# A change to a kernel

A Trainium2 kernel in Tile. Each change is traced through the code before it is run; then its result is given, and at the end why.

## The inputs

From the reference program:

~~~python
D_MODEL = 1024
BATCH = 1
SEQ = 512
DEPTH = 1
CHUNK = 64
CONV_CH = D_MODEL
CONV_WIDTH = 31
SG_WIDTH = D_MODEL
SG_HEADS = 8
SG_HEAD_DIM = SG_WIDTH // SG_HEADS
SG_BLOCK = 128
N_GROUPS = 4
EXPERTS_PER_GROUP = 8
N_EXPERTS = N_GROUPS * EXPERTS_PER_GROUP
TOP_K = 2
D_EXPERT = D_MODEL // 2
EXPERT_BLOCK = 256
IN_COLS = 2 * CONV_CH + 2 * SG_WIDTH + 2 * D_MODEL
EPS = 1e-6
DEPTH_2 = 2
N_META = 16
MIX_WIDTH = D_MODEL
ATTN_WIDTH = MIX_WIDTH // 2
CONV_WIDTH_2 = MIX_WIDTH - ATTN_WIDTH
HEAD_DIM = 64
N_Q_HEADS = ATTN_WIDTH // HEAD_DIM
N_KV_HEADS = 2
GROUP = N_Q_HEADS // N_KV_HEADS
KV_WIDTH = N_KV_HEADS * HEAD_DIM
CONV_GROUPS = 8
CONV_K = 3
WINDOW = 128
BLOCK = 128
LEAD_PAD = BLOCK - N_META
ROPE_THETA = 500000.0
ROT_DIM = HEAD_DIM // 4
D_FF = 4 * D_MODEL
IN_WIDTH = ATTN_WIDTH + 2 * KV_WIDTH + 3 * CONV_WIDTH_2
_drawn_inputs = setup_inputs
def setup_inputs(seed=0):
    out = dict(first_inputs(seed))
    for name, value in second_inputs(seed + 1).items():
        if name != "x":
            out[name + "_2"] = value
    return out
def setup_inputs(seed=0):
    import zlib
    import numpy as np
    out = dict(_drawn_inputs(seed))
    spreads = {}
    factors = {'sg_ln_g': 8.712,
     'b_sg': 18.482,
     'b_router_group': 50.854,
     'b_router_expert': 31.675,
     'sinks_2': 8.0,
     'conv_b': 3.312,
     'conv_ln_g': 5.864,
     'conv_ln_b': 6.898,
     'b_conv_out': 2.813,
     'sg_ln_b': 23.046,
     'b_sg_out': 3.339,
     'b_out': 3.79,
     'norm_ffn_g': 5.009}
    for name, (base, spread) in spreads.items():
        noise = np.random.default_rng([zlib.crc32(name.encode()), seed]).standard_normal(out[name].shape)
        drawn = base * np.exp(spread * noise) if base else spread * noise
        out[name] = __import__('jax').numpy.asarray(drawn.astype(out[name].dtype))
    for name, factor in factors.items():
        out[name] = (out[name] * factor).astype(out[name].dtype)
    return out
~~~

## The kernel

This version passes the check below. Parts that the changes do not touch are left out, as marked.

~~~python
from collections import deque
from contextlib import ExitStack
import numpy as np
import concourse.bacc as _bacc
import concourse.bass as bass
import concourse.tile as tile
from concourse import mybir
from concourse.bass import ds
from concourse.bass_utils import run_bass_kernel_spmd
F32 = mybir.dt.float32
F32R = mybir.dt.float32r
BF16 = mybir.dt.bfloat16
# ... lines 13 to 15 left out
AX = mybir.AxisListType
PSUM = bass.MemoryType.PSUM
D = 1024
KC = 8
T = 512
# ... lines 21 to 23 left out
UNIT = 1024
NE = 32
NSTAT = 2
NHEAVY = 6
KEY = 1024
NLIGHT = 8
EARLY = 3
# ... lines 31 to 39 stand in the diff
CKS = 39
PARTS = 5
COMB = 18
CWAIT = 3
GWAIT = 2
# ... lines 45 to 51 stand in the diff
        "end": (4, 8, 10, 15, 18, 21, 1, 4, 5),
    },
    {
        "conv": (7, 14, 15, 15, 24, 24, 1, 4, 5), "mlp": (4, 8, 11, 11, 18, 20, 1, 4, 5),
# ... lines 56 to 58 left out
SLOTS = (
    {
        "norm": 40, "rows": 49, "rest": 50, "keys": 54, "q0": 59, "q1": 59, "vrows": 61, "q2": 65, "q3": 70,
# ... lines 62 to 69 left out
    {
        "norm": 40, "rows": 50, "rest": 54, "keys": 52, "q0": 55, "q1": 62, "vrows": 58, "q2": 63, "q3": 68,
# ... lines 72 to 79 left out
WARM1 = 10
# ... lines 81 to 84 left out
        self.at, n = {}, 0
# ... lines 86 to 89 left out
C1 = Cols([
    ("g_mix", 8), ("b_a1", 8), ("b_a2", 8), ("b_u", 8), ("b_ga", 8), ("b_gb", 8),
    ("conv_b", 8), ("cln_g", 8), ("cln_b", 8), ("b_co", 8), ("b_so", 8), ("b_out", 8),
    ("g_ffn", 8), ("g_fin", 8), ("g_sg", 8), ("conv_w", 8 * TAPS),
# ... lines 94 to 100 stand in the diff
    def __init__(self, nc, raw, parts, ahead):
        self.nc, self.raw, self.parts, self.ahead = nc, raw, parts, ahead
        self.todo, self.ready, self.split = deque(), deque(), 0
        self.late, self.loaded, self.lag = deque(), deque(), False
        self.n, self.spare = 0, {}
    def plan(self, *sources):
        self.todo.extend((s, True) for s in sources)
    def plan_raw(self, *sources):
        self.todo.extend((s, False) for s in sources)
    def _emit(self):
        nc = self.nc
        self.load(1)
        w, cut = self.loaded.popleft()
        if not cut:
            self.ready.append((w, None))
            return
        hi = self.parts.tile([128, UNIT], F32R, tag="whi", name="whi")
        lo = self.parts.tile([128, UNIT], F32R, tag="wlo", name="wlo")
# ... lines 119 to 124 left out
    def lower(self):
        while self.late:
            lo, w, hi = self.late.popleft()
            self.nc.vector.tensor_tensor(lo, w, hi.bitcast(F32), op=ALU.subtract)
    def begin(self, n, parts):
        src, m = [self.todo.popleft()[0] for _ in range(n)], UNIT // parts
        w = [self.raw.tile([128, UNIT], F32, tag="raw", name="raw") for _ in range(n)]
        for _ in range(n):
            self.ready.append((self.parts.tile([128, UNIT], F32R, tag="whi", name="whi"),
                               self.parts.tile([128, UNIT], F32R, tag="wlo", name="wlo")))
            self.split += 1
        pieces = [(i, slice(j * m, j * m + m)) for j in range(parts) for i in range(n)]
        self.cuts = deque((w[i], self.ready[i], s) for i, s in pieces)
        return [lambda i=i, s=s: self.nc.sync.dma_start(w[i][:, s], src[i][:, s]) for i, s in pieces]
    def cut(self, n):
        for _ in range(n):
            w, (hi, lo), s = self.cuts.popleft()
            self.nc.scalar.activation(hi[:, s], w[:, s], AF.Copy)
            self.nc.vector.tensor_tensor(lo[:, s], w[:, s], hi[:, s].bitcast(F32), op=ALU.subtract)
    def load(self, n):
        while self.todo and len(self.loaded) < n:
            src, cut = self.todo.popleft()
# ... lines 147 to 158 stand in the diff
        if u[1] is not None:
            self.split -= 1
        return u
    def prefetch(self, n):
        while (self.todo or self.loaded) and (not self.ready or self.split < n and len(self.ready) - self.split < 6):
            self._emit()
class Kernel:
    def __init__(self, tc, a, dbg=None):
        self.tc, self.nc, self.a, self.dbg = tc, tc.nc, a, dbg or {}
        self.bg = deque()
    def run_bg(self, n):
        while n > 0 and self.bg:
            n -= self.bg.popleft()()
    def split(self, hi, lo, src):
        self.nc.scalar.activation(hi, src, AF.Copy)
        self.nc.vector.tensor_tensor(lo, src, hi.bitcast(F32), op=ALU.subtract)
    def mm3(self, out, whi, wlo, xhi, xlo, first, last):
        mm = self.nc.tensor.matmul
        mm(out, whi, xhi, start=first, stop=False)
        mm(out, whi, xlo, start=False, stop=False)
        mm(out, wlo, xhi, start=False, stop=last)
    def dense(self, ps, x, w=None, ks=range(KC)):
# ... lines 181 to 184 left out
    def mm3x(self, out, shi, slo, whi, wlo, first, last):
        mm = self.nc.tensor.matmul
        mm(out, shi, whi, start=first, stop=False)
        mm(out, shi, wlo, start=False, stop=False)
        mm(out, slo, whi, start=False, stop=last)
# ... lines 190 to 211 left out
        self.nc.tensor.matmul(ps, self.ones, diag, start=True, stop=True)
    def consts(self, pool):
# ... lines 214 to 216 left out
        self.ones = pool.tile([128, 128], F32, name="ones")
# ... lines 218 to 231 left out
    def cst(self, name, n=None):
        o, w = CS.at[name]
        return self.cs[:, o:o + (n or w)]
    def col(self, name, i):
        o, _ = C1.at[name]
        return self.c1[:, o + i:o + i + 1]
    TT = [(i * 128, 128) for i in range(NT)]
    def chunk(self, name, dt=F32):
        return self.ck.tile([128, T], dt, tag="ck", bufs=CKS, name=name)
    def bank(self, name, shape=(128, T)):
        return self.ps.tile(list(shape), F32, tag="bank", bufs=8, name=name)
    def block1(self, x1):
        nc, tc, a, ws = self.nc, self.tc, self.a, self.ws
        chunk, bank, col = self.chunk, self.bank, self.col
        tt, ts, stt, act = nc.vector.tensor_tensor, nc.vector.tensor_scalar, nc.vector.scalar_tensor_tensor, nc.scalar.activation
        mm = nc.tensor.matmul
        bg, lanes, due, state = deque(), deque(), [], {"credit": 0.0}
# ... lines 249 to 270 left out
        held = []
# ... lines 272 to 279 left out
        def later(steps, f):
            due.append([steps, f])
# ... lines 282 to 287 left out
        def products(ps, x, ahead=4):
# ... lines 289 to 295 left out
        with ExitStack() as es:
            rp = es.enter_context(tc.tile_pool(name="rp1", bufs=1, side="right", reuse_waits="tile"))
            def tmp(name, dt=F32):
                return rp.tile([128, T], dt, tag="tmp", bufs=5, name=name)
            def small(name):
                return rp.tile([128, NT], F32, tag="small", bufs=4, name=name)
# ... lines 302 to 310 left out
            xg, xn, sq, acc = [], [], [], tmp("acc")
# ... lines 312 to 338 left out
                act(rp.tile([128, 1], F32, name="early"), self.eps, AF.Sigmoid)
# ... lines 340 to 350 left out
            rows = {}
# ... lines 352 to 355 left out
            def padded(name):
                return rp.tile([128, T + ypad], F32, tag="A", bufs=KC, name=name)
# ... lines 358 to 392 left out
            def sum_sq():
                spend(0.6)
                first = sqs.popleft() if "acc" not in state else state["acc"]
# ... lines 396 to 431 left out
            first = []
            for c in range(KC):
                p2, p1 = bank("p"), bank("p")
                if c < EARLY:
# ... lines 436 to 442 left out
                    def early(c=c, p2=p2, p1=p1):
# ... lines 444 to 465 left out
                            return bass.AP(tensor=a["rows"].tensor, offset=a["rows"].offset + i * D + h * T, ap=[[0, n], [1, T]])
# ... lines 467 to 513 left out
            def sg_bias():
                for h in range(2):
                    pw = bank("pw")
# ... lines 517 to 519 left out
            def sg_rows(i):
                pw = bank("pw")
# ... lines 522 to 545 left out
            def head(h):
# ... lines 547 to 585 left out
            while bg or lanes or due:
# ... lines 587 to 589 left out
            def conv_out(c, p):
                stt(ga[c], p, col("b_co", c), ga[c], op0=ALU.add, op1=ALU.mult)
                tt(mixb[c], mixb[c], ga[c], op=ALU.add)
                mix.append((chunk("mh", F32R), chunk("ml", F32R)))
                self.split(*mix[c], mixb[c])
            p = [bank("p") for _ in range(3)]
# ... lines 596 to 599 left out
                    products(p[c:], yn)
                conv_out(c, p[c])
        return mix
    def mixed(self, x1, mix, rp, rt):
# ... lines 604 to 609 stand in the diff
            nc.sync.dma_start(x[c], self.a["xT"][c])
        acc, hg = self.chunk("acc"), [None] * KC
        tok = rt.tile([128, NT, D], F32, name="tok")
        pl = [self.bank("pl") for _ in range(NT)]
        def tokens(c):
# ... lines 615 to 617 left out
            p = self.bank("pt")
# ... lines 619 to 621 left out
        early = [self.bank("p") for _ in range(2)]
        w = [self.ws.get(2 - i) for i in range(2)]
        for ks in (range(KC - 1), range(KC - 1, KC)):
            for p, u in zip(early, w):
# ... lines 626 to 643 left out
                nc.scalar.activation(rp.tile([128, 1], F32, name="warm"), self.eps, AF.Sqrt)
        tokens(KC - 1)
        return acc, tok, pl
    def warm(self, n, bank=None):
        p = (bank or self.bank)("warm")
        for _ in range(n):
            self.nc.tensor.matmul(p.rearrange("p (a b) -> p a b", a=4), self.ones_b,
                                  self.ones_b[:, None, :].to_broadcast([128, 4, 128]), start=True, stop=True)
    def router(self, acc, tok, pl, rp):
        nc, a = self.nc, self.a
        V, tt = nc.vector, nc.vector.tensor_tensor
        def new(name, *shape, dt=F32, pool=None):
            return (pool or rp).tile([128] + list(shape), dt, name=name)
        def keep(name, *shape, dt=F32):
            return new(name, *shape, dt=dt, pool=self.cp)
        def first(name, vals, m, iota, n):
            e = new(name + "_e", NT, n)
            tt(e, vals, m[:, :, None].to_broadcast([128, NT, n]), op=ALU.is_equal)
            io = iota[:, None, :].to_broadcast([128, NT, n])
            tt(e, e, io, op=ALU.mult)
            i = new(name + "_i", NT)
            V.tensor_reduce(i, e, op=ALU.min, axis=AX.X)
# ... lines 666 to 674 stand in the diff
        for t in range(NT):
            V.scalar_tensor_tensor(L[:, t], pl[t][:, :n], r[:, t:t + 1], br, op0=ALU.mult, op1=ALU.add)
        hh, hl = [[None] * 2 for _ in range(NT)], [[None] * 2 for _ in range(NT)]
        for h in range(2):
            for t in range(NT):
                hh[t][h] = self.chunk("hh", F32R)
                nc.scalar.activation(hh[t][h], tok[:, t, h * 512:h * 512 + 512], AF.Copy, scale=r[:, t:t + 1])
        self.hh, self.hl = hh, hl
        def lower(h):
            for t in range(NT):
                hl[t][h] = self.chunk("hl", F32R)
                V.scalar_tensor_tensor(hl[t][h], tok[:, t, h * 512:h * 512 + 512], r[:, t:t + 1],
                                       hh[t][h].bitcast(F32), op0=ALU.mult, op1=ALU.subtract)
        gl, el = L[:, :, 0:4], L[:, :, 4:n].rearrange("p t (g e) -> p t g e", g=4)
        gm = new("gm", NT)
        V.tensor_reduce(gm, gl, op=ALU.max, axis=AX.X)
        gd = new("gd", NT, 4)
        tt(gd, gl, gm[:, :, None].to_broadcast([128, NT, 4]), op=ALU.subtract)
        og = first("g", gl, gm, self.cst("g4"), 4)
        m4 = new("m4", NT, 4, 8)
        tt(m4, el, og[:, :, :, None].to_broadcast([128, NT, 4, 8]), op=ALU.mult)
        e8 = new("e8", NT, 8)
        V.tensor_reduce(e8, m4.rearrange("p t g e -> p t e g"), op=ALU.add, axis=AX.X)
        v1, v2 = new("v1", NT), new("v2", NT)
        V.tensor_reduce(v1, e8, op=ALU.max, axis=AX.X)
        o1 = first("e1", e8, v1, self.cst("e8"), 8)
        V.scalar_tensor_tensor(e8, o1, -3.0e38, e8, op0=ALU.mult, op1=ALU.add)
        V.tensor_reduce(v2, e8, op=ALU.max, axis=AX.X)
        o2 = first("e2", e8, v2, self.cst("e8"), 8)
        A = []
# ... lines 705 to 708 left out
        A = [t.rearrange("p t g e -> p t (g e)") for t in A]
        As, Ab = new("As", NT, NE), new("Ab", NT, NE, dt=BF16)
        tt(Ab, A[0], A[1], op=ALU.add)
        tt(As, A[0], A[1], op=ALU.add)
        self.warm(30)
# ... lines 714 to 722 left out
        cum, cnt = new("cum", NT, NE), new("cnt", NE)
        V.tensor_copy(cum, pk[:, :NT * NE].rearrange("p (t e) -> p t e", e=NE))
        self.rw = rw = keep("rw", NT, 64)
        V.scalar_tensor_tensor(rw[:, :, 0:NE], cum, 1.0, As, op0=ALU.add, op1=ALU.mult)
# ... lines 727 to 735 stand in the diff
            nc.scalar.activation(gd, gd, AF.Exp)
            nc.scalar.activation(ex, ex, AF.Exp)
            tt(gd[:, :, 0:1], gd[:, :, 0:1], gd[:, :, 1:2], op=ALU.add)
            tt(gd[:, :, 2:3], gd[:, :, 2:3], gd[:, :, 3:4], op=ALU.add)
            gs = new("gs", NT)
            tt(gs[:, :, None], gd[:, :, 0:1], gd[:, :, 2:3], op=ALU.add)
            V.scalar_tensor_tensor(w[0], ex, 1.0, gs, op0=ALU.add, op1=ALU.mult)
            V.reciprocal(w[0], w[0])
            tt(w[1], ex, w[0], op=ALU.mult)
            tt(tw, A[0], w[0][:, :, None].to_broadcast([128, NT, NE]), op=ALU.mult)
# ... lines 746 to 770 stand in the diff
                nc.tensor.transpose(pq[:64, t * 128:(t + 1) * 128], rw[:, t], self.ident)
            rwT = self.chunk("rwT")
            nc.scalar.activation(rwT[:64], pq[:64], AF.Copy)
            self.rwT = rwT
        def placed():
            pp = self.bank("pp")
            for t in range(NT):
                nc.tensor.matmul(pp[:, t * 64:(t + 1) * 64], self.rwT[:64, t * 128:(t + 1) * 128], perm[:64],
# ... lines 779 to 782 left out
        cc = new("cc", 1)
        def keys():
            kc = new("kc", NT, NE)
            pk_ = new("pkey", NE)
            V.tensor_scalar(pk_, pos, float(KEY), None, op0=ALU.mult)
            V.scalar_tensor_tensor(junk, cnt, 1.0, self.cst("eye32"), op0=ALU.mult, op1=ALU.mult, accum_out=cc)
            tt(kc, cum, pk_[:, None, :].to_broadcast([128, NT, NE]), op=ALU.add)
            for i in range(2):
                tt(tw, A[i], kc, op=ALU.mult)
                k = keep(f"key{i}", NT)
                V.tensor_reduce(k, tw, op=ALU.add, axis=AX.X)
                self.key.append(k)
            for i in range(2):
                kd.append(self.chunk("kd"))
                self.diag(kd[i], self.key[i], self.TT)
        def keys_rows(i):
            pb, kb = self.bank("pb"), self.chunk("keyb")
# ... lines 800 to 807 stand in the diff
            over, self.nov, self.oov = new("over", NE), keep("nov", NE), keep("oov", NE)
            tt(over, pn[:, :NE], self.cst("cap"), op=ALU.subtract)
            V.tensor_scalar(self.nov, over, 0.0, None, op0=ALU.is_gt)
            for i in range(1, 4):
                V.scalar_tensor_tensor(self.nov, over, float(128 * i), self.nov, op0=ALU.is_gt, op1=ALU.add)
            self.ntot = keep("ntot", 1, dt=I32)
            with nc.allow_low_precision(reason="a small count"):
                V.tensor_reduce(self.ntot, self.nov, op=ALU.add, axis=AX.X)
        def starts(i):
            g = self.chunk("gt").rearrange("p (a b) -> p a b", b=NE)
            tt(g, self.cst("iota32")[:, None, :].to_broadcast([128, 16, NE]),
               self.cst("iota32")[:, i * 16:i * 16 + 16, None].to_broadcast([128, 16, NE]), op=ALU.is_lt)
            tt(g, g, self.nov[:, None, :].to_broadcast([128, 16, NE]), op=ALU.mult)
            V.tensor_reduce(self.oov[:, i * 16:i * 16 + 16], g, op=ALU.add, axis=AX.X)
# ... lines 822 to 853 stand in the diff
                        out.append(due.pop(0))
                due = [("down", g, b, k) for k in range(4)]
        return out + due
    def expert_units(self):
        we, nc = self.a["we"], self.nc
        state = {}
        def src(p, j):
            def get():
                if p < NSTAT:
                    return we[p, j]
                if p not in state:
                    state[p] = nc.sync.value_load(self.eoi[0:1, p:p + 1], min_val=0, max_val=NE - 1)
# ... lines 866 to 880 stand in the diff
        P = []
# ... lines 882 to 894 stand in the diff
    def gather(self, g, *cs):
        blocks, P = self.groups[g], self.onehot[g]
        n = 128 * len(blocks)
        pg = [self.bank("pg") for _ in cs]
        for s, src in enumerate((self.hh, self.hl)):
            for p, c in zip(pg, cs):
                for t in range(NT):
                    self.nc.tensor.matmul(p[:, :n], src[t][c // 4][:, (c % 4) * 128:(c % 4) * 128 + 128],
                                          P[t], start=s == t == 0, stop=s == 1 and t == NT - 1)
        for p, c in zip(pg, cs):
            self.nc.scalar.activation(self.gathered(g, c), p[:, :n], AF.Copy)
    def gathered(self, g, c):
        n = 128 * len(self.groups[g])
        k = T // n
        return self.xg[g][c // k][:, c % k * n:c % k * n + n]
    def experts(self, x1, rp, rest):
        nc, ws = self.nc, self.ws
# ... lines 912 to 928 stand in the diff
        acc = {}
# ... lines 930 to 945 stand in the diff
            V.tensor_copy(us, acc["gu"][1])
            return gs, us
        def hidden(g, b, gs, us):
            pt = [self.bank("gT"), self.bank("uT")]
            for src, dst in zip((gs, us), pt):
                for f in range(4):
                    s = slice(f * 128, f * 128 + 128)
                    nc.tensor.transpose(dst[:, s], src[:, s], self.ident)
            h = hs[g, b] = self.chunk("hs")
            nc.scalar.activation(h, pt[0], AF.Silu)
            V.tensor_tensor(h, h, pt[1], op=ALU.mult)
# ... lines 957 to 985 stand in the diff
            else:
                both = [rp.tile([128, UNIT], F32R, tag="y", bufs=6, name="y") for _ in range(2)]
            for h in range(2):
                yh, yl = (t[:, h * T:h * T + T] for t in both)
                nc.scalar.activation(yh, py[h], AF.Copy, scale=wc)
                V.scalar_tensor_tensor(yl, py[h], wc, yh.bitcast(F32), op0=ALU.mult, op1=ALU.subtract)
                ys.append((yh, yl))
            return ys, pt
        def combine(batch, c, bank=self.bank):
            pc = bank("pc")
            last = len(batch) - 1
            for n, (ys, pt) in enumerate(batch):
                yh, yl = ys[c // 4]
                s = slice((c % 4) * 128, (c % 4) * 128 + 128)
                mm(pc, yh[:, s], pt, start=n == 0, stop=False)
                mm(pc, yl[:, s], pt, start=False, stop=n == last)
            V.tensor_tensor(x1[c], x1[c], pc, op=ALU.add)
        class Spread:
            def __init__(self):
                self.pieces, self.left, self.credit = deque(), 1, 0.0
            def put(self, pieces, slots, wait):
                self.pieces.extend(pieces)
                self.left, self.credit, self.wait = slots, 0.0, wait
            def slot(self, n=1):
                if self.pieces:
                    self.left -= n
                    self.wait -= n
                    if self.wait < 0:
                        self.credit += n * len(self.pieces) / max(self.left + n, 1)
                        self.run(int(self.credit + 1e-6))
            def run(self, n):
                for _ in range(min(n, len(self.pieces))):
                    self.credit -= 1
                    self.pieces.popleft()()
        gathers, combines = Spread(), Spread()
        def slot(n=1):
            gathers.slot(n)
            combines.slot(n)
        def later(batch):
# ... lines 1025 to 1057 stand in the diff
                    ahead = steps.index(("gu", g + 1, 0, 0)) - i
                    gathers.put([lambda g=g, c=c: self.gather(g + 1, c) for c in range(KC)]
                                + [lambda g=g: setup_weights(g + 1)], ahead - 1, GWAIT if g else 0)
# ... lines 1061 to 1071 stand in the diff
        tt, ts, stt = V.tensor_tensor, V.tensor_scalar, V.scalar_tensor_tensor
        ctr = rp.tile([128, 1], F32, name="ctr")
        V.memset(ctr, 0.0)
        n = nc.values_load(self.ntot[0:1, 0:1], min_val=0, max_val=NE + 16)
        with tc.For_i(0, n, 1):
            def new(name, *shape, dt=F32):
                return rp.tile([128] + list(shape), dt, name=name)
            d, m, kk = new("od", NE), new("om", NE), new("ok", NE)
            ts(d, self.oov, ctr, -1.0, op0=ALU.subtract, op1=ALU.mult)
            tt(m, self.nov, d, op=ALU.is_gt)
            stt(m, d, 0.0, m, op0=ALU.is_ge, op1=ALU.mult)
            stt(kk, self.cst("iota32"), float(KEY), self.cst("cap"), op0=ALU.mult, op1=ALU.add)
            stt(kk, d, 128.0, kk, op0=ALU.mult, op1=ALU.add)
            key, ef, ei = new("okey", 1), new("oef", 1), new("oei", 1, dt=I32)
            stt(kk, kk, 1.0, m, op0=ALU.mult, op1=ALU.mult, accum_out=key)
            stt(m, m, 1.0, self.eo, op0=ALU.mult, op1=ALU.mult, accum_out=ef)
# ... lines 1088 to 1090 left out
            io = self.chunk("oio")[:, :128]
            ts(io, self.cst("iota128"), key, None, op0=ALU.add)
            P, Pw, Pt = self.chunk("oP"), self.chunk("oPw"), self.chunk("oPt")
            for t in range(NT):
                s = slice(t * 128, t * 128 + 128)
                k0, k1 = (self.key[i][:, t:t + 1] for i in range(2))
                w0, w1 = (self.wts[i][:, t:t + 1] for i in range(2))
# ... lines 1098 to 1102 left out
            pw = self.bank("pw")
# ... lines 1104 to 1119 left out
            def weights(j, h):
                w = self.chunk("ow")
                nc.sync.dma_start(w, self.a["we"][ds(e, 1), j].rearrange("o p n -> (o p) n")[:, h * 512:h * 512 + 512])
                return w
# ... lines 1124 to 1138 left out
            py = [self.bank("y0"), self.bank("y1")]
# ... lines 1140 to 1142 left out
            base = new("obase", 1)
# ... lines 1144 to 1150 left out
            for c in range(KC):
                pc = self.bank("pc")
# ... lines 1153 to 1156 left out
    MID = 272
# ... lines 1158 to 1161 left out
        return self.p2.tile([128, 2, 512], F32, tag="mm", bufs=3, name=name)
# ... lines 1163 to 1175 left out
    def products(self, units, outs, x, hook=None, order=range(KC)):
        mm = self.nc.tensor.matmul
# ... lines 1178 to 1185 left out
    def parts(self, ps, meta):
# ... lines 1187 to 1190 left out
    def dense2(self, x, meta=True, hook=None):
        u, ps = self.ws.get(), self.pair("p")
        self.products([u], [self.parts(ps, meta)], x, hook)
        return self.whole(ps, meta)
    class Maker:
        def __init__(self, order, *stages):
            self.order, self.stages, self.n = list(order), stages, 0
        def step(self):
# ... lines 1199 to 1206 left out
    def leave(self, x, meta, evac, chain, make, at):
        us, ps = [self.ws.get(2) for _ in range(3)], [self.pair("p") for _ in range(3)]
# ... lines 1209 to 1227 left out
    def enter(self, x, meta, chain, makers, evac, at, order=range(KC)):
        us, ps = [self.ws.get(2 - i) for i in range(3)], [self.pair("p") for _ in range(3)]
# ... lines 1230 to 1248 left out
    class Chain:
        def __init__(self, k, mean, meta, cols=None):
            self.k, self.mean, self.meta, self.cols = k, mean, meta, cols
            self.acc = [k.c2.tile([128, k.MID], F32, tag="acc", bufs=4, name="acc") for _ in range(2)]
# ... lines 1253 to 1308 left out
                t = k.c2.tile([128, 4], F32, tag="pw", bufs=4, name="pw")
# ... lines 1310 to 1320 left out
                t = [k.c2.tile([128, 4], F32, tag="pw", bufs=4, name="pw") for _ in range(2)]
# ... lines 1322 to 1329 left out
    def col2(self, l, name, i):
        o, _ = C2.at[name]
# ... lines 1332 to 1339 left out
    def block2(self, h, left, out):
        nc, a = self.nc, self.a
        V = nc.vector
        tt, ts, stt = V.tensor_tensor, V.tensor_scalar, V.scalar_tensor_tensor
# ... lines 1344 to 1361 left out
        of, op = C1.at["g_fin"][0], C2.at["pre"][0]
# ... lines 1363 to 1382 left out
        def first(c):
# ... lines 1384 to 1397 left out
        us, ps = [self.ws.get(2 - i) for i in range(3)], [self.pair("p") for _ in range(3)]
        self.products(us, [self.parts(p, True) for p in ps], aa, first)
        early = []
# ... lines 1401 to 1439 left out
        for l in range(2):
# ... lines 1441 to 1444 left out
            later = deque()
# ... lines 1446 to 1484 left out
            def keys():
# ... lines 1486 to 1502 left out
            def scores(u, j):
# ... lines 1504 to 1507 left out
                hs = slice(2 * j, 2 * j + 2)
# ... lines 1509 to 1524 left out
            def exponentials(u, j):
                nq, ncol, pv = u.nq, u.ncol, u.pv[j]
                hs = slice(2 * j, 2 * j + 2)
                nm, sk = (u.sm[:nq, n, hs] for n in (1, 2))
                for kv in range(2):
                    S = u.S[kv][j] = self.chunk2("S")[:nq, :2 * ncol].rearrange("p (h k) -> p h k", h=2)
                    for c in range(2):
                        act(S[:, c], pv[kv][:, c], AF.Exp, bias=nm[:, c, kv:kv + 1], scale=0.125,
                            accum_out=u.sm[:nq, 3, 2 * j + c, kv:kv + 1])
# ... lines 1534 to 1559 left out
            def tile(t):
                u = Tile()
                u.nq, u.q0 = 128, NM + t * 128
                u.k0 = 0 if t == 0 else u.q0 - 128
                u.ncol = 144 if t == 0 else 256
                u.m0 = 256 - u.ncol
                own = vtok[:, t * 128:t * 128 + 128]
                if t == 0:
                    u.blocks = [(0, NM, vmeta), (NM, 128, own)]
                else:
                    u.blocks = [(0, 128, vtok[:, t * 128 - 128:t * 128]), (128, 128, own)]
                return u
# ... lines 1572 to 1693 left out
            early = []
# ... lines 1695 to 1698 left out
            pw = None
            for qt in range(4):
# ... lines 1701 to 1717 left out
                for c in range(KC if qt < 3 else 5):
# ... lines 1719 to 1727 left out
                    if qt == 2 and c == 0:
                        pw = sq.powers()
# ... lines 1730 to 1737 left out
            if last:
                def put(make):
                    def out_(hf):
                        order, normed, plus = make(hf)
# ... lines 1742 to 1752 left out
            else:
                aa, early = [None] * KC, []
# ... lines 1755 to 1775 left out
def rope_consts():
    d = np.arange(128) % 64
    pos = np.arange(528, dtype=np.float32)
    inv = np.power(np.float32(500000.0), -np.arange(0, 16, 2, dtype=np.float32) / np.float32(16)).astype(np.float32)
    ang = (pos[None, :] * inv[d % 8][:, None]).astype(np.float32).astype(np.float64)
    on = (d < 16)[:, None]
    tab = np.stack([np.where(on, np.cos(ang), 1.0), np.where(on, np.sin(ang), 0.0)], axis=1).astype(np.float32)
    rot = np.zeros((128, 128), np.float32)
# ... lines 1784 to 1788 left out
    q, j = np.arange(128)[:, None], np.arange(256)[None, :]
    ok = np.where(j < 128, j > q, j - 128 <= q)
    return tab, rot, np.where(ok, 0.0, -1.0e30).astype(np.float32)
def shape_consts():
    p, rows = np.arange(128), lambda v: np.broadcast_to(np.asarray(v), (128, len(v)))
    e = np.arange(NE)
    v = {
        "ident": p[:, None] == p, "tri": p[:, None] < p, "ii": p[:, None] % 64 == np.arange(64),
        "eye32": p[:, None] % 32 == e,
        "iota64": rows(np.arange(64)), "iota128": rows(p), "iota32": rows(e),
        "g4": rows(np.arange(4) - 4), "e8": rows(np.arange(8) - 8),
# ... lines 1800 to 1806 stand in the diff
    f = lambda n: np.asarray(i[n], dtype=np.float32)
    w_in, b_in = f("w_in")[0], f("b_in")[0]
    blocks = [w_in[:, j * D:(j + 1) * D] for j in range(6)]
    bb = [b_in[j * D:(j + 1) * D] for j in range(6)]
    cols = lambda v: v.reshape(-1, 128).T
    o = {}
    o["xT"] = np.ascontiguousarray(f("x")[0].T.reshape(KC, 128, T))
# ... lines 1814 to 1823 left out
    o["c1"] = np.concatenate([vals[n] for n in C1.at], axis=1)
    o["rows"] = np.stack([bb[3], f("sg_ln_b")[0], f("b_sg")[0].reshape(-1)])
# ... lines 1826 to 1853 left out
        c2.append(np.concatenate([v[n] for n in C2.at], axis=1))
# ... lines 1855 to 1865 left out
def body(tc, a):
    nc = tc.nc
    with ExitStack() as es:
        k = Kernel(tc, a)
        cp = es.enter_context(tc.tile_pool(name="cp", bufs=1))
        raw = es.enter_context(tc.tile_pool(name="raw", bufs=RAW))
        parts = es.enter_context(tc.tile_pool(name="parts", bufs=PARTS))
        es.enter_context(tc.manual_schedule())
        k.consts(cp)
        k.ws = Stream(nc, raw, parts, 3)
        k.ws.plan(*[a["w1"][i] for i in range(a["w1"].shape[0])])
        k.expert_units()
        k.ws.plan(*[a["w2"][i] for i in range(a["w2"].shape[0])])
# ... lines 1879 to 1883 left out
        with ExitStack() as e1:
            k.ck = e1.enter_context(tc.tile_pool(name="ck", bufs=1))
            k.ps = e1.enter_context(tc.tile_pool(name="ps", bufs=1, space=PSUM))
            mix = k.block1(x2)
# ... lines 1888 to 1893 stand in the diff
                    left = k.experts(x2, rp, rest)
        k.c2 = es.enter_context(tc.tile_pool(name="c2", bufs=1, reuse_waits="tile"))
        k.p2 = es.enter_context(tc.tile_pool(name="p2", bufs=1, space=PSUM, reuse_waits="tile"))
        k.block2(h, left, a["out"])
def kernel(**inputs):
    arrays = pack(inputs)
    nc = _bacc.Bacc("TRN2", target_bir_lowering=False, num_devices=1)
    a = {n: nc.dram_tensor(f"in_{n}", v.shape, F32, kind="ExternalInput").ap() for n, v in arrays.items()}
    a["out"] = nc.dram_tensor("out_0", [KC, 128, T], F32, kind="ExternalOutput").ap()
# ... lines 1903 to 1905 left out
    return np.ascontiguousarray(r.results[0]["out_0"].reshape(D, T).T)[None]
~~~

## The check

Each version is built for the chip and then run in the instruction-level simulator with its race detector on. The run must end, and the outputs must be finite and agree with the reference within bounds. A version can fail by a data race, a semaphore race, a deadlock, NaN or inf, wrong values, a read of memory that it has not written, or a refusal by the build. The simulator fills memory that was never written with NaN and refuses most reads of bytes that still belong to an earlier tile. Tile gives a tile its slot at its first write; tiles of one tag take their slots in the order in which the code first writes them, while other ready work may be reordered; a deadlock over slots is found when the kernel is built. The race detector takes semaphore waits and drains, with what follows from them, as order. Queue order serves between TensorE's matmuls and transposes, except in the row-tile case below; on another engine it does not order a compute instruction's write after an earlier compute instruction's read, whatever the distance. It also counts as data races, when nothing orders them, two engines on one PSUM bank and 32-partition quadrant, reads included; two matmuls from different row tiles of one tiling mode into one bank and quadrant; and two Pool instructions in which different Q7 cores both read or both write the same 16 partitions, the cores being counted from each operand's start partition. A wait on an engine's compute instruction covers its earlier compute instructions. Most reads of SBUF or PSUM bytes last written under another tensor's name are refused, padding included.

## Change 1, to the kernel above

~~~diff
--- before.py
+++ after.py
@@ -31,9 +31,12 @@
 STEP = 0.66
 LATE = 2
 LOAD = 5
+NCH = 6
 EXTRA = 6
 RING = 18
 TAIL = 8
+AHEAD = 14
+OVER = 7
 RST = 10
 POS = (1, 3, 4)
 RAW = 8
@@ -45,7 +48,7 @@
 FIRST = 4
 NFIN = 2
 SQL = 3
-ORDER = ("QH", "LH", "QH", "LH", "QH", "LH", "QL")
+ORDER = ("MH",) * 6 + ("MM",)
 TURNS = (
     {
         "conv": (4, 12, 15, 16, 24, 24, 2, 4, 8), "mlp": (6, 10, 12, 15, 14, 24, 1, 4, 6),
@@ -94,7 +97,7 @@
 ])
 CS = Cols([
     ("ident", 128), ("tri", 128), ("ii", 64), ("eye32", 32), ("iota64", 64), ("iota128", 128), ("iota32", 32),
-    ("g4", 4), ("e8", 8), ("sort", 32), ("cap", 32), ("off", 1), ("pid", 1), ("p64", 1), ("p32", 1),
+    ("g4", 4), ("e8", 8), ("sort", 32), ("cap", 32), ("off", 1), ("pid", 1), ("p64", 1), ("p3", 1),
 ])
 C2 = Cols([("pre", 8), ("post", 8), ("mpre", 8), ("mpost", 8), ("ag", 4), ("cg", 4), ("cw", 12)])
 class Stream:
@@ -147,12 +150,18 @@
             new = self.spare.get(self.n)
             w = new() if new else self.raw.tile([128, UNIT], F32, tag="raw", name="raw")
             self.n += 1
-            self.nc.sync.dma_start(w, src() if callable(src) else src)
+            s = src() if callable(src) else src
+            if isinstance(w, list):
+                for i, t in enumerate(w):
+                    self.nc.sync.dma_start(t, s[:, i * T:i * T + T])
+            else:
+                self.nc.sync.dma_start(w, s)
             self.loaded.append((w, cut))
     def take(self):
         if not self.ready:
             self._emit()
-        return self.ready.popleft()[0]
+        w = self.ready.popleft()[0]
+        return w if isinstance(w, list) else [w[:, :T], w[:, T:]]
     def get(self, ahead=None):
         self.prefetch(1 + (self.ahead if ahead is None else ahead))
         u = self.ready.popleft()
@@ -604,6 +613,8 @@
         nc = self.nc
         wr = rp.tile([128, KC, 4 + NE], F32, name="wr")
         nc.sync.dma_start(wr, self.a["wr"])
+        self.br, br = rp.tile([128, 4 + NE], F32, name="br"), self.a["br"]
+        nc.sync.dma_start(self.br, bass.AP(tensor=br.tensor, offset=br.offset, ap=[[0, 128], [1, 4 + NE]]))
         x = []
         for c in range(KC):
             x.append(self.chunk("x0"))
@@ -666,9 +677,7 @@
             o = new(name + "_o", NT, n)
             tt(o, io, i[:, :, None].to_broadcast([128, NT, n]), op=ALU.is_equal)
             return o
-        n = 4 + NE
-        br = new("br", n)
-        nc.sync.dma_start(br, bass.AP(tensor=a["br"].tensor, offset=a["br"].offset, ap=[[0, 128], [1, n]]))
+        n, br = 4 + NE, self.br
         pr, r = self.bank("pr"), new("r", NT)
         self.rstd_cols(pr, r, self.TT, acc, self.mean[:, :1])
         L = new("L", NT, n)
@@ -727,9 +736,8 @@
         V.tensor_scalar(rw[:, :, 0:NE], rw[:, :, 0:NE], -1.0, None, op0=ALU.add)
         V.tensor_copy(cnt, pn[:, :NE])
         tw, junk = new("tw", NT, NE), new("junk", NE)
-        pos, perm = new("pos", NE), new("perm", 64)
+        pos, perm, pc = new("pos", NE), new("perm", 64), new("pc", 1)
         w = self.wts = [keep("w1", NT), keep("w2", NT)]
-        gt = [self.chunk("gt") for _ in range(2)]
         def weights():
             ex = new("ex", NT)
             tt(ex, v2, v1, op=ALU.subtract)
@@ -746,25 +754,25 @@
             tt(rw[:, :, NE:], A[1], w[1][:, :, None].to_broadcast([128, NT, NE]), op=ALU.mult)
             tt(rw[:, :, NE:], rw[:, :, NE:], tw, op=ALU.add)
         def order():
-            ck = new("ck", NE)
+            ck, own = new("ck", NE), new("own", 1)
             V.scalar_tensor_tensor(ck, cnt, float(NE), self.cst("sort"), op0=ALU.mult, op1=ALU.add)
-            for i in range(2):
-                g = gt[i].rearrange("p (a b) -> p a b", b=NE)
-                tt(g, ck[:, None, :].to_broadcast([128, 16, NE]),
-                   ck[:, i * 16:i * 16 + 16, None].to_broadcast([128, 16, NE]), op=ALU.is_gt)
-                V.tensor_reduce(pos[:, i * 16:i * 16 + 16], g, op=ALU.add, axis=AX.X)
-            pc = new("pc", 1)
-            V.scalar_tensor_tensor(junk, pos, 1.0, self.cst("eye32"), op0=ALU.mult, op1=ALU.mult, accum_out=pc)
-            V.tensor_scalar(pc, pc, self.cst("off"), None, op0=ALU.add)
-            V.tensor_scalar(perm, self.cst("iota64"), pc, None, op0=ALU.is_equal)
+            V.scalar_tensor_tensor(junk, ck, 1.0, self.cst("eye32"), op0=ALU.mult, op1=ALU.mult, accum_out=own)
+            V.scalar_tensor_tensor(junk, ck, own, self.ones[:, :NE], op0=ALU.is_gt, op1=ALU.mult, accum_out=pc)
+            po = new("po_", 1)
+            V.tensor_scalar(po, pc, self.cst("off"), None, op0=ALU.add)
+            V.tensor_scalar(perm, self.cst("iota64"), po, None, op0=ALU.is_equal)
         def order_pe():
-            weights()
             po = self.bank("po")
             nc.tensor.matmul(po[:, :NE], self.cst("pid")[:NE].to_broadcast([NE, 128]), perm[:NE, :NE],
                              start=True, stop=True)
+            nc.tensor.matmul(po[:, NE:2 * NE], pc[:NE].to_broadcast([NE, 128]), self.cst("eye32")[:NE],
+                             start=True, stop=True)
+            return po
+        def order_end(po):
             self.eo, self.eoi = keep("eo", NE), keep("eoi", NE, dt=I32)
             V.tensor_copy(self.eoi, po[:, :NE])
             V.tensor_copy(self.eo, po[:, :NE])
+            V.tensor_copy(pos, po[:, NE:2 * NE])
         def rows():
             pq = self.bank("pq")
             for t in range(NT):
@@ -800,8 +808,6 @@
             nc.tensor.matmul(pb, self.ones, kd[i], start=True, stop=True)
             nc.scalar.activation(kb, pb, AF.Copy)
             self.keyb.append(kb)
-        def pause():
-            pass
         def overs():
             pn = self.bank("pn")
             nc.tensor.matmul(pn[:, :NE], cc[:NE].to_broadcast([NE, 128]), perm[:NE, :NE], start=True, stop=True)
@@ -822,32 +828,35 @@
         def begin():
             self.xg, self.onehot = {}, {}
             self.setup(0)
-            self.warm(8)
+            self.warm(12)
+            order()
             lower(0)
+            self.gather(0, 0, 1, 2, 3)
+            po = order_pe()
             lower(1)
-            self.gather(0, 0, 1, 2, 3)
-            order()
+            order_end(po)
             self.gather(0, 4, 5)
             self.gather(0, 6, 7)
-        return begin, [order_pe, rows, placed, keys, pause, pause, lambda: keys_rows(0), lambda: keys_rows(1), overs, lambda: starts(0), lambda: starts(1)]
+        return begin, ([weights, rows, placed, keys], [lambda: keys_rows(0), lambda: keys_rows(1)],
+                       [overs, lambda: starts(0), lambda: starts(1)])
     @staticmethod
     def places():
         o = NSTAT + NHEAVY
         left = {
-            "H": [[p] for p in range(NSTAT, o)],
-            "L": [[p, p + 1] for p in range(o, o + NLIGHT, 2)],
-            "Q": [list(range(p, p + 4)) for p in range(o + NLIGHT, NE, 4)],
+            "H": [[(p, 0, 128)] for p in range(NSTAT, o)],
+            "M": [[(p, 0, 64), (p + NLIGHT, 64, 32), (p + 2 * NLIGHT, 96, 32)] for p in range(o, o + NLIGHT)],
         }
-        groups = [[list(range(NSTAT))]]
+        groups = [[[(p, 64 * p, 64) for p in range(NSTAT)]]]
         for pair in ORDER:
             groups.append([left[x].pop(0) for x in pair])
         assert not any(left.values())
         return groups
     @staticmethod
     def steps(groups):
-        out, due = [], []
+        out = [("gu", 0, 0, i) for i in range(8)] + [("down", 0, 0, k) for k in range(4)]
+        due = []
         for g, blocks in enumerate(groups):
-            for b in range(len(blocks)):
+            for b in range(len(blocks) if g else 0):
                 for i in range(8):
                     out.append(("gu", g, b, i))
                     while due and i >= FIRST + (7 - FIRST) * (4 - len(due)) // 4:
@@ -866,15 +875,22 @@
                 return we[ds(state[p], 1), j].rearrange("o p n -> (o p) n")
             return get
         groups = self.groups = self.places()
-        for kind, g, b, j in self.steps(groups):
-            self.ws.plan_raw(*[src(p, j + 8 * (kind == "down")) for p in groups[g][b]])
-        first = self.a["w1"].shape[0] - 2
+        steps = [[src(p, j + 8 * (kind == "down")) for p, _, _ in groups[g][b]] for kind, g, b, j in self.steps(groups)]
+        head, steps = sum(steps[:12], []), steps[12:]
+        self.ws.plan_raw(*head[16:], *head[NCH:16], *head[:NCH])
+        for units in steps:
+            self.ws.plan_raw(*units)
+        first, n = self.a["w1"].shape[0] - 2, len(head)
         for e in range(12 * NE - TAIL):
-            i = e if e < RING else (e - EXTRA) % RING
-            if e in range(RING, RING + EXTRA) or i < RAW:
-                continue
-            tag = ("whi", "wlo")[(i - RAW) % 2]
-            self.ws.spare[first + e] = lambda tag=tag: self.ws.parts.tile([128, UNIT], F32, tag=tag, name="ew")
+            i = (e - n - EXTRA) % RING if e >= n + EXTRA else (e + RING - RAW) % RING if e < RING else None
+            if i is not None and i < RING - RAW:
+                tag = ("whi", "wlo")[i % 2]
+                self.ws.spare[first + e] = lambda tag=tag: self.ws.parts.tile([128, UNIT], F32, tag=tag, name="ew")
+        for e in range(RING, n):
+            self.ws.spare[first + e] = lambda: [self.chunk("cw") for _ in range(2)]
+    def preload(self):
+        u = [self.ws.take() for _ in range(12 * NSTAT)]
+        self.head = deque(u[-NCH:] + u[8:-NCH] + u[:8])
     def setup(self, g):
         blocks, table = self.groups[g], self.rwp if g else self.rw
         nb = len(blocks)
@@ -882,13 +898,16 @@
         for i in range(2):
             pt = self.chunk("P", F32R)[:, :2 * nb * 128].rearrange("p (t n) -> p t n", t=2)
             for b, ps in enumerate(blocks):
-                n = len(ps)
-                m = 128 // n
-                io = self.cst("iota128", m)
-                self.nc.vector.tensor_tensor(
-                    pt[:, :, b * 128:b * 128 + 128].rearrange("p t (q j) -> p t q j", q=n),
-                    io[:, None, None, :].to_broadcast([128, 2, n, m]),
-                    table[:, 2 * i:2 * i + 2, ps[0]:ps[0] + n, None].to_broadcast([128, 2, n, m]), op=ALU.is_equal)
+                for m in sorted({m for _, _, m in ps}):
+                    own = [(p, o) for p, o, n in ps if n == m]
+                    n, p, o = len(own), own[0][0], b * 128 + own[0][1]
+                    step = own[1][0] - p if n > 1 else 1
+                    io = self.cst("iota128", m)
+                    self.nc.vector.tensor_tensor(
+                        pt[:, :, o:o + n * m].rearrange("p t (q j) -> p t q j", q=n),
+                        io[:, None, None, :].to_broadcast([128, 2, n, m]),
+                        table[:, 2 * i:2 * i + 2, p:p + (n - 1) * step + 1:step, None].to_broadcast([128, 2, n, m]),
+                        op=ALU.is_equal)
             P += [pt[:, 0], pt[:, 1]]
         self.xg[g] = [self.chunk("xg") for _ in range(2 * nb)]
         self.onehot[g] = P
@@ -912,17 +931,16 @@
         V, mm = nc.vector, nc.tensor.matmul
         groups, xg, onehot = self.groups, self.xg, self.onehot
         wsl, hs = {}, {}
-        first = self.a["w1"].shape[0] - 2 + RING
+        first = self.a["w1"].shape[0] - 2 + 12 * NSTAT
         for i in range(EXTRA):
             ws.spare[first + i] = lambda: rp.tile([128, UNIT], F32, tag="y", bufs=6, name="spare")
         def setup_weights(g):
             table = self.rwp if g else self.rw
             pw = self.bank("pw")
             for b, ps in enumerate(groups[g]):
-                m = 128 // len(ps)
-                for q, p in enumerate(ps):
+                for p, o, m in ps:
                     for t in range(NT):
-                        mm(pw[q * m:q * m + m, b:b + 1], onehot[g][t][:, b * 128 + q * m:b * 128 + q * m + m].bitcast(F32),
+                        mm(pw[o:o + m, b:b + 1], onehot[g][t][:, b * 128 + o:b * 128 + o + m].bitcast(F32),
                            table[:, t, NE + p:NE + p + 1], start=t == 0, stop=t == NT - 1)
             wsl[g] = rp.tile([128, 2], F32, tag="wsl", bufs=4, name="wsl")
             V.tensor_copy(wsl[g][:, :len(groups[g])], pw[:, :len(groups[g])])
@@ -930,16 +948,14 @@
         def gu(g, b, j):
             if j == 0:
                 acc["gu"] = self.bank("gate"), self.bank("up")
-            n = len(groups[g][b])
-            m = 128 // n
-            w = [ws.take() for _ in range(n)]
+            ps = groups[g][b]
+            w = [ws.take() if g else self.head.popleft() for _ in ps]
             po = acc["gu"][j % 2]
             for kk in range(2):
                 c = 2 * (j // 2) + kk
                 x = self.gathered(g, c)[:, b * 128:b * 128 + 128]
-                for q in range(n):
-                    mm(po[q * m:q * m + m], x[:, q * m:q * m + m], w[q][:, kk * 512:kk * 512 + 512],
-                       start=c == 0, stop=c == KC - 1)
+                for (_, o, m), u in zip(ps, w):
+                    mm(po[o:o + m], x[:, o:o + m], u[kk], start=c == 0, stop=c == KC - 1)
         def gu_end():
             gs, us = self.chunk("gs"), self.chunk("us")
             nc.scalar.activation(gs, acc["gu"][0], AF.Copy)
@@ -957,29 +973,27 @@
         def to_tokens(g, b, final):
             ps = groups[g][b]
             base = rp.tile([128, 1], F32, tag="base", bufs=2, name="base")
-            V.tensor_scalar(base, self.cst({1: "pid", 2: "p64", 4: "p32"}[len(ps)]), float(ps[0] * KEY), None, op0=ALU.add)
+            V.tensor_scalar(base, self.cst({1: "pid", 2: "p64", 3: "p3"}[len(ps)]), float(ps[0][0] * KEY), None, op0=ALU.add)
             pt = ws.parts.tile([128, UNIT], F32R, tag="whi", name="PT")[:, :T] if final else self.chunk("PT", F32R)
             V.tensor_scalar(pt, self.keyb[0], base, None, op0=ALU.is_equal)
             V.scalar_tensor_tensor(pt, self.keyb[1], base, pt.bitcast(F32), op0=ALU.is_equal, op1=ALU.add)
             return pt
         def down(g, b, k, final):
-            n = len(groups[g][b])
-            m = 128 // n
+            ps = groups[g][b]
             if k == 0:
-                acc["y"] = to_tokens(g, b, final), [self.bank("y0"), self.bank("y1")]
-            pt, py = acc["y"]
-            w = [ws.take() for _ in range(n)]
+                acc["y"] = [self.bank("y0"), self.bank("y1")]
+            py = acc["y"]
+            w = [ws.take() if g else self.head.popleft() for _ in ps]
             if final and k == 0:
                 ws.load(LOAD)
             if final and k == 3:
                 ws.prefetch(LATE)
             for h in range(2):
-                for q in range(n):
+                for q, ((_, o, m), u) in enumerate(zip(ps, w)):
                     i = (h + q) % 2
-                    mm(py[i][q * m:q * m + m], hs[g, b][:, k * 128 + q * m:k * 128 + q * m + m], w[q][:, i * 512:i * 512 + 512],
-                       start=k == 0, stop=k == 3)
+                    mm(py[i][o:o + m], hs[g, b][:, k * 128 + o:k * 128 + o + m], u[i], start=k == 0, stop=k == 3)
         def down_end(g, b, final):
-            pt, py = acc["y"]
+            pt, py = to_tokens(g, b, final), acc["y"]
             ys, wc = [], wsl[g][:, b:b + 1]
             if final:
                 both = [ws.parts.tile([128, UNIT], F32R, tag=n, name="y") for n in ("whi", "wlo")]
@@ -1025,33 +1039,40 @@
             if batch:
                 combines.run(99)
                 combines.put([lambda c=c: combine(batch, c) for c in range(KC)], COMB, CWAIT)
+        early, keyrows, rest = rest
+        early = dict(zip((1, 3, 4, 5, 7), early + [lambda: setup_weights(0)]))
         rest = deque(rest)
         batch, prev = [], None
-        rest.insert(8, lambda: setup_weights(0))
         steps = self.steps(groups)
         for i, (kind, g, b, j) in enumerate(steps):
             if kind == "down":
                 final = i >= len(steps) - 4
                 if final and j == 0:
-                    later(batch)
-                    batch = []
                     combines.run(len(combines.pieces) - 5)
                     hidden(*prev)
-                    combines.run(len(combines.pieces) - 3)
+                if not g and j == 0:
+                    gathers.run(2)
+                    hidden(*prev)
+                    gathers.run(2)
+                    prev = None
                 down(g, b, j, final)
-                slot()
+                if final:
+                    combines.run(2)
+                else:
+                    slot()
+                if not g and j < 2:
+                    keyrows[j]()
                 if j == 3:
                     batch.append(down_end(g, b, final))
                     if final:
                         combines.run(99)
                         self.warm(WARM1)
-                        self.overflow(x1, rp)
                         return [lambda bank, c=c: combine(batch, c, bank) for c in range(KC)]
                     if len(batch) == 2:
                         later(batch)
                         batch = []
                 continue
-            if b == 0 and j == (0 if g else POS[2] + 1):
+            if b == 0 and j == (0 if g else 5):
                 gathers.run(99)
                 if g + 1 < len(groups):
                     self.setup(g + 1)
@@ -1061,11 +1082,17 @@
             gu(g, b, j)
             if j == 1 and prev:
                 hidden(*prev)
-            if rest and (j > 1 if g else j in POS or j > POS[2]):
+            if not g and j in early:
+                early[j]()
+            if g and rest and j > 1:
                 rest.popleft()()
             slot()
             if j == 7:
                 prev = (g, b) + gu_end()
+                if (g, b) == (OVER, len(groups[g]) - 1):
+                    gathers.run(99)
+                    ws.load(AHEAD)
+                    self.overflow(x1, rp)
     def overflow(self, x1, rp):
         nc, tc = self.nc, self.tc
         V, mm = nc.vector, nc.tensor.matmul
@@ -1800,7 +1827,7 @@
         "sort": rows(NE - 1 - e + np.where(e < NSTAT, (NSTAT - e) * 2 ** 17, 0)),
         "cap": rows(np.select([e < NSTAT, e < NSTAT + NHEAVY, e < NSTAT + NHEAVY + NLIGHT], [64, 128, 64], 32)),
         "off": np.where((p >= 32) & (p < 64), 32, 0)[:, None], "pid": p[:, None], "p64": p[:, None] % 64 + KEY * (p[:, None] // 64),
-        "p32": p[:, None] % 32 + KEY * (p[:, None] // 32),
+        "p3": np.where(p < 64, p, p % 32 + KEY * np.where(p < 96, 8, 16))[:, None],
     }
     return np.concatenate([v[n] for n in CS.at], axis=1).astype(np.float32)
 def pack(i):
@@ -1888,6 +1915,7 @@
             with tc.tile_pool(name="rs", bufs=1, side="right", reuse_waits="tile") as rs:
                 with tc.tile_pool(name="rt", bufs=1, side="right", reuse_waits="tile") as rt:
                     acc, tok, pl = k.mixed(x2, mix, rs, rt)
+                    k.preload()
                     begin, rest = k.router(acc, tok, pl, rs)
                     begin()
                 with tc.tile_pool(name="rp", bufs=1, side="right", reuse_waits="tile") as rp:
~~~

### Trace

1. Hunks in order.
- Constants: `NCH = 6`, `AHEAD = 14`, `OVER = 7`; `ORDER` becomes six "MH" and one "MM".
- `CS`: "p32" becomes "p3".
- `Stream.load`/`take`: a unit may be a list of two [128,512] chunks; `take` returns two halves.
- `mixed`/`router`: `br` is loaded earlier, into `self.br`.
- `order`, `order_pe`, `order_end`: position by accumulator, a second matmul into bank "po", no "gt" pair.
- `begin` and its returned lists: new issue order.
- `places`, `steps`: blocks become (p, offset, width); group 0 runs alone for 12 steps.
- `expert_units`, `preload`: ring of raw/whi/wlo slots, six units in "cw" chunks.
- `setup`, `setup_weights`, `gu`, `down`, `down_end`, `to_tokens`: new indices; PT is built in `down_end`.
- `experts`: new schedule; `overflow` moves to after the last gu, behind `ws.load(AHEAD)`.
- `shape_consts`, `body`: "p3" values and the `k.preload()` call.

2. Counts in `places`. H = positions 2..7 (6), M = p 8..15 with p+8 = 16..23 and p+16 = 24..31. `ORDER` takes 6+2 = 8 M and 6 H, so the assert holds. Groups are 0..7. Caps are 64, 128, 64, 32, matching widths 64, 128, 64/32/32. "p3" gives p below 64, then p%32+8·KEY, then p%32+16·KEY; with base `ps[0][0]*KEY` the keys match. Output starts 0, 64 and 96 are legal column tiles. Closed.

3. `setup`, M block: m=32 gives own = [(p+8,64),(p+16,96)], n=2, step 8, slice p+8 : p+17 : 8, two entries, written at o=64 for 64 columns. m=64 gives one entry. Group 0: two of 64, step 1. Closed.

4. `order`. "eye32" is p%32 == e, so own[p] = ck[p%32]; pc counts ck[e] > own, which is the old rank. Partitions 32..63 repeat it and "off" adds 32, so `perm[:64]` has both blocks. Is `pos` right? `pc[:NE].to_broadcast` against `eye32[:NE]` gives pc[e] on every partition. It is copied in `order_end` before `keys` reads it. The second `start=True` in bank "po" clears bits of a finished region, not data; the Trainium skill's PSUM page says only bits are cleared. Both matmuls use rows 0..31. `junk` and `own` are ordered by Tile's tracked dependencies. Closed.

5. Early work. `zip((1,3,4,5,7), ...)` puts weights at 1, rows at 3, placed at 4, keys at 5, setup_weights(0) at 7. `self.setup(1)` comes at j=5 before that gu, so `rwp` from j=4 exists. Key rows are made at down 0 and 1; `to_tokens` now reads them at `down_end`, j=3. Closed. `self.gather(0, 0, 1, 2, 3)` needs only half 0 of hh/hl, and `lower(0)` precedes it; `lower(1)` precedes channels 4..7. Closed.

6. `preload`. Head has 24 units: planned [16:], [6:16], [:6]. e=0..7 give i=10..17, raw; e=8..17 give i=0..9, five whi and five wlo; e=18..23 are six pairs of chunks. `u[-6:] + u[8:-6] + u[:8]` restores order. Chunks: cw 12 + hh 8 + hl 8 + P 2 + xg 2 = 32 of 39 through `begin`. The cw tiles serve gu 0..2 and are free before setup(1) asks for six. Closed.

7. Spares e=24..29 in tag "y", 6 slots. Can they lock against group 0's y pair? `down_end(0,0)` takes two slots, held until the combine that follows down(1,0,3). gu(1,0,0) takes e24..26, and gu(1,0,1) takes e27..29. Slots 2..5 serve e24..27; e28 needs one more. e24..26 were read by matmuls already issued at gu(1,0,0), and the slot allocator draws from freed slots, so e28 and e29 can follow e24 and e25. Under strict rotation this would lock, but the described allocator has a free pool. Closed on that reading.

8. Last units. Total is (2+24+6)·12 = 384. For group 7, b=1, `steps` pops the four down(7,0) at i=4,4,5,6 (thresholds 4,4,5,6), so at gu(7,1,7) only down(7,1,0..3) remains: 4·3 = 12 units, e=372..383. `take` loads one at a time, so `loaded` is empty here and 372 units have been taken.

9. `ws.load(AHEAD)` loops `while self.todo and len(self.loaded) < n`, so 14 DMAs: e=372..383 and then two units of `w2`, planned directly after the experts. Tiles: e=372..375 give i = 342%18 = 0 to 3, two whi and two wlo. Spares end at `12 * NE - TAIL` = 376, so e=376..383 use `self.raw.tile`: exactly eight, and `RAW = 8`. Their slots come from e=364..371, all consumed by gu(7,1). The two `w2` units have no printed spare and use raw too, the ninth and tenth live raw tiles. Lines 1879 to 1883, after the `w2` plan, are left out; a spare registered there would change this.

10. Who frees a slot for the ninth? Every raw slot holds one of e=376..383, first read in down(7,1,1), when e=375..377 are taken. Those matmuls are issued after `self.overflow(x1, rp)`. Could the DMA simply wait while TensorE goes on? Without a loop it could. But `overflow` opens `with tc.For_i(0, n, 1)`, whose back edge is an all-engine barrier, and its body issues `nc.sync.dma_start(w, ...)` on the same queue behind the blocked load. The loop stands between the load and the only instructions that can release its slot, and the scheduler cannot move those matmuls across it. So the load waits on down(7,1,1), which waits on the loop, which waits on the sync queue holding the load.

11. Did the earlier form meet this? There `ws.load(LOAD)` ran in the final down after four of sixteen units: e=372..376, a single raw unit of the tail, and `overflow` came after every take. Its `prefetch(LATE)` also ran after the last take. So only the new call asks for ten raw tiles before a loop.

12. Remaining places. At `overflow`, the gate/up banks are evacuated by `gu_end`, and `prev`'s gs/us chunks simply live across the loop. The final PT, y and two split units need four whi of five. Nothing further is found.

13. Weighing: arithmetic, one-hot and rank changes hold. The one fault found is fourteen loads with eight raw slots across a loop: a slot cycle, independent of data and met while building. The doubt is an unseen spare for the first `w2` units. The forecast is a deadlock over slots.

Verdict before the run: it deadlocks (chance of passing: 32 in 100).

### Result

The version deadlocked.

~~~text
DeadlockException: Deadlock detected!
Tile raw_7048 (needed by I-7049, InstDMACopy from kernel.py::158) is waiting for a slot of tag 'raw' (without tag= or offset=, a tile's tag is its name) of pool 'raw' (bufs=8); all of that tag's slots are held by raw_7032, raw_7034, raw_7036, raw_7038, raw_7040, raw_7042, raw_7044, raw_7046.
If the tiles on a line above must be live at the same time, raise bufs= for their tag or give some of them another tag.
  line 1931, in kernel: with tile.TileContext(nc) as tc:
~~~

## Trying a fix

Steps 9 and 10 found it: the eight holders raw_7032 to raw_7046 fit e=376..383, and raw_7048, loaded by I-7049, fits the first `w2` unit. `AHEAD = 14` asks two units too many; the repair must stop at the twelve expert units left before `overflow`.

~~~diff
--- before.py
+++ after.py
@@ -36,5 +36,5 @@
 RING = 18
 TAIL = 8
-AHEAD = 14
+AHEAD = 12
 OVER = 7
 RST = 10
~~~

Twelve loads put e=372..375 into whi and wlo and e=376..383 into the eight raw slots, all freed by matmuls issued before the loop. `ws.load(LOAD)` then finds nine units and adds none, and `prefetch(LATE)` starts `w2` after the last take, with raw slots released by the down steps. The remaining risk is a fault behind this one, such as chunk or bank use in the moved `overflow`, whose body is partly unseen. Chance of passing: 83 in 100.

The patched version deadlocked.

~~~text
DeadlockException: Deadlock detected!
Tile oio_7100 (needed by I-7064, BassTileLoopBlock from kernel.py::1103) is waiting for a slot of tag 'ck' of pool 'ck' (bufs=39); only 22 of that tag's slots are held (by PT_6778, PT_6999, gs_7020, hh_3442, hh_3444, hh_3446, hh_3448, hh_3450, hh_3452, hh_3454, hh_3456, hl_3589, hl_3591, hl_3593, hl_3595, hl_3640, hl_3642, hl_3644, hl_3646, keyb_3907, keyb_3915, us_7021), but this control-flow block can't start until as many are free as its body uses.
If the tiles on a line above must be live at the same time, raise bufs= for their tag or give some of them another tag.
  line 1931, in kernel: with tile.TileContext(nc) as tc:
~~~

### A second try, on top of the first

The run shows the first fault gone and another behind it: the loop block I-7064, whose oio_7100 heads the message, lacks ck slots. Of 39, 22 are held, so 17 are free and the body needs more. `hh`, `hl` and `keyb` hold 18. The other four are PT_6778 and PT_6999, waiting for queued combines, and gs_7020 and us_7021, waiting for `hidden`; both come after the moved `overflow` call. The earlier version ran `overflow` after these uses, likely with 21 free. A repair can give those four back before the loop. `combines.run(99)` and `hidden(*prev)` do so there, and the last `hs` goes to a "y" slot, so that it holds no chunk. Raising `CKS` would rest on unprinted space.

~~~diff
--- before.py
+++ after.py
@@ -968,5 +968,8 @@
                     s = slice(f * 128, f * 128 + 128)
                     nc.tensor.transpose(dst[:, s], src[:, s], self.ident)
-            h = hs[g, b] = self.chunk("hs")
+            if (g, b) == (OVER, len(groups[g]) - 1):
+                h = hs[g, b] = rp.tile([128, UNIT], F32, tag="y", bufs=6, name="hs")[:, :T]
+            else:
+                h = hs[g, b] = self.chunk("hs")
             nc.scalar.activation(h, pt[0], AF.Silu)
             V.tensor_tensor(h, h, pt[1], op=ALU.mult)
@@ -1048,7 +1051,4 @@
             if kind == "down":
                 final = i >= len(steps) - 4
-                if final and j == 0:
-                    combines.run(len(combines.pieces) - 5)
-                    hidden(*prev)
                 if not g and j == 0:
                     gathers.run(2)
@@ -1092,4 +1092,7 @@
                 if (g, b) == (OVER, len(groups[g]) - 1):
                     gathers.run(99)
+                    hidden(*prev)
+                    prev = None
+                    combines.run(99)
                     ws.load(AHEAD)
                     self.overflow(x1, rp)
~~~

Only `hh`, `hl` and `keyb` should hold chunks at the loop: 18, leaving 21, as the earlier version likely left. The combined batch frees its four "y" slots, so `hs` fits among six, and the final y pair comes from `parts`. The gate, up, transpose and combine banks are all read before the loop. The twelve loads still cross it. The left-out body could need another tag's slots, which keeps some doubt. Chance of passing: 85 in 100.

The patched version passed the check.

The run bears out both cures together. Part of the loop body is left out, so its exact need of chunks is not known: 17 free were too few, and the 21 that the second try counts as free would be enough. It was not run on a chip, and no hunk of the second patch was tested alone. The patch keeps the early loads and loop but gives up combines during the last down, where `combines.run(2)` finds nothing. The first try's "must stop" is too strong: by step 10's argument, moving the loop back behind the last takes would also remove the first fault. The second try's reason why `hs` fits is wrong: `hidden(*prev)` comes before `combines.run(99)`, and `hs` fits as the fifth of six beside the batch's four `y` tiles.

## Why change 1 failed

Two rules decide, both from the messages: a tile needs a free slot of its tag, which here only reads behind the loop could free, and, as the second message puts it, this loop block can't start until as many slots are free as its body uses. The second counts whatever lives across the loop, though its last use comes soon after. Before the change `overflow` stood behind the last take of an expert unit, the last `hidden` and every combine but those of the last block, whose PT and y tiles lie in `parts`; this protected both counts.

On a chip. The build stops while the instructions are being ordered, so no program exists and nothing reaches a chip.

The trace in hindsight. The forecast of a deadlock was right, and steps 9 and 10 decided it. Step 12 is false where gs/us "simply live across the loop" and "Nothing further is found": with two PT chunks they starved the loop body, as the second run showed. Step 11 is false: "after four of sixteen units: e=372..376, a single raw unit". The old last block came from "QL", an L of two positions, so its down phase had eight units; two were taken, and `load(5)` fetched e=378..382, all five raw. Step 9's "all consumed by gu(7,1)" is right only as a time: e=366..368 are read by `down(7,0,3)`, which is issued before gu(7,1,7). Step 10's "Every raw slot ... first read in down(7,1,1)" holds only for e=376 and 377; 378..380 are read in `down(7,1,2)`, 381..383 in `down(7,1,3)`. Step 9's doubt over an unseen spare is settled by the ninth raw tile. Step 7 rested on a reading of the allocator; the patched version passes with those lines kept.

To carry over. When a change moves loads, other uses of tiles or the loop itself past one another, count for each tag the tiles first written before the loop and last used after it. If they exceed the tag's slots, one of them waits for a slot that only work behind the loop frees. If they fit, what they and the tiles last used in the loop leave free can still be too few for the loop block to start, as the second run showed. A prefetch with a fixed count may reach into the next weight stream, whose units count as well.
